# Row merging of the branch outputs moved to the Pool engine, with split first-sum DMAs on per-half semaphores and shifted gate and evacuation order

A Trainium2 kernel in raw Bass, reviewed for correctness before it was run.

## The reference

~~~python
import jax, jax.numpy as jnp
from jax import lax
import numpy as np
D_MODEL = 2048
BATCH = 1
SEQ = 512
DEPTH = 1
DEC_BATCH = 8
DEC_SEQ = 1
PAST_LEN = 2048
PAGE_SIZE = 128
N_HEADS = 16
N_KV_HEADS = 2
HEAD_DIM = 64
GROUP = N_HEADS // N_KV_HEADS
ATTN_WIDTH = N_HEADS * HEAD_DIM
KV_WIDTH = N_KV_HEADS * HEAD_DIM
WINDOW = 128
BLOCK = WINDOW
ROPE_THETA = 10000.0
CONV_WIDTH = D_MODEL // 2
CONV_K = 3
D_FF = 5632
PLE_DIM = 256
RMS_EPS = 1e-6
IN_COLS = ATTN_WIDTH + 2 * KV_WIDTH + 3 * CONV_WIDTH + 2 * D_MODEL
kernel_name = "hybrid_swa_sink_shortconv_convffn_step"
def rmsnorm(x, g):
    xf = x.astype(jnp.float32)
    y = xf * lax.rsqrt(jnp.mean(xf * xf, axis=-1, keepdims=True) + RMS_EPS)
    return (y * g.astype(jnp.float32)).astype(x.dtype)
def rope(x, pos):
    half = HEAD_DIM // 2
    inv = ROPE_THETA ** (-jnp.arange(half, dtype=jnp.float32) / half)
    ang = pos.astype(jnp.float32)[:, None] * inv[None, :]
    cos = jnp.cos(ang)[None, :, None, :]
    sin = jnp.sin(ang)[None, :, None, :]
    xf = x.astype(jnp.float32)
    x1, x2 = xf[..., :half], xf[..., half:]
    return jnp.concatenate([x1 * cos - x2 * sin, x2 * cos + x1 * sin], axis=-1).astype(x.dtype)
def causal_dwconv(u, prev, w):
    full = jnp.concatenate([prev.astype(u.dtype), u], axis=1)
    T = u.shape[1]
    out = w[0] * full[:, 0:T]
    for k in range(1, CONV_K):
        out = out + w[k] * full[:, k:k + T]
    return out, full[:, -(CONV_K - 1):]
def sink_attention(q, k, v, mask, sinks):
    scale = HEAD_DIM ** -0.5
    s = jnp.einsum('nbqkgd,nbckd->nbkgqc', q, k).astype(jnp.float32) * scale
    s = jnp.where(mask[None, :, None, None], s, -jnp.inf)
    sink = sinks.astype(jnp.float32).reshape(N_KV_HEADS, GROUP)[None, None, :, :, None, None]
    sink = jnp.broadcast_to(sink, s.shape[:-1] + (1,))
    pr = jax.nn.softmax(jnp.concatenate([s, sink], axis=-1), axis=-1)[..., :-1]
    return jnp.einsum('nbkgqc,nbckd->nbqkgd', pr.astype(v.dtype), v)
def window_attention_prompt(q, k, v, sinks):
    N, T = q.shape[:2]
    nb = T // BLOCK
    qb = q.reshape(N, nb, BLOCK, N_KV_HEADS, GROUP, HEAD_DIM)
    kb = k.reshape(N, nb, BLOCK, N_KV_HEADS, HEAD_DIM)
    vb = v.reshape(N, nb, BLOCK, N_KV_HEADS, HEAD_DIM)
    def with_prev(xb):
        prev = jnp.pad(xb[:, :-1], ((0, 0), (1, 0), (0, 0), (0, 0), (0, 0)))
        return jnp.concatenate([prev, xb], axis=2)
    qi = jnp.arange(BLOCK)[:, None]
    ci = jnp.arange(2 * BLOCK)[None, :]
    rel = BLOCK + qi - ci
    band = (rel >= 0) & (rel < WINDOW)
    blk = jnp.arange(nb)[:, None, None]
    mask = band[None] & ((blk > 0) | (ci >= BLOCK)[None])
    o = sink_attention(qb, with_prev(kb), with_prev(vb), mask, sinks)
    return o.reshape(N, T, ATTN_WIDTH)
def window_attention_sample(q, k, v, buf_k, buf_v, sinks):
    N, T = q.shape[:2]
    kf = jnp.concatenate([buf_k.astype(k.dtype), k], axis=1)
    vf = jnp.concatenate([buf_v.astype(v.dtype), v], axis=1)
    qpos = PAST_LEN + jnp.arange(T)
    kpos = PAST_LEN - WINDOW + jnp.arange(WINDOW + T)
    rel = qpos[:, None] - kpos[None, :]
    mask = ((rel >= 0) & (rel < WINDOW))[None]
    o = sink_attention(q.reshape(N, 1, T, N_KV_HEADS, GROUP, HEAD_DIM), kf[:, None], vf[:, None], mask, sinks)
    return o.reshape(N, T, ATTN_WIDTH), kf[:, -WINDOW:], vf[:, -WINDOW:]
def layer(x, p, pos, prev_k, prev_v, prev_conv, prev_ffn, w, prompt):
    (g_mix_pre, g_mix_post, g_ffn_pre, g_ffn_post, w_in, sinks, conv_w, w_attn_branch,
     w_conv_branch, b_gate, w_o, w_ffn_up, ffn_conv_w, ffn_conv_b, w_ffn_down, w_ple, w_ple_gate) = w
    N, T = x.shape[:2]
    h = rmsnorm(x, g_mix_pre)
    proj = h @ w_in
    splits = [ATTN_WIDTH, ATTN_WIDTH + KV_WIDTH, ATTN_WIDTH + 2 * KV_WIDTH,
              ATTN_WIDTH + 2 * KV_WIDTH + CONV_WIDTH, ATTN_WIDTH + 2 * KV_WIDTH + 2 * CONV_WIDTH,
              ATTN_WIDTH + 2 * KV_WIDTH + 3 * CONV_WIDTH, ATTN_WIDTH + 2 * KV_WIDTH + 3 * CONV_WIDTH + D_MODEL]
    q, k, v, cb, cc, cu, ga, gb = jnp.split(proj, splits, axis=-1)
    q = rope(q.reshape(N, T, N_HEADS, HEAD_DIM), pos)
    k = rope(k.reshape(N, T, N_KV_HEADS, HEAD_DIM), pos)
    v = v.reshape(N, T, N_KV_HEADS, HEAD_DIM)
    if prompt:
        a = window_attention_prompt(q, k, v, sinks)
        new_k, new_v = k[:, -WINDOW:], v[:, -WINDOW:]
        prev_conv = jnp.zeros((N, CONV_K - 1, CONV_WIDTH), x.dtype)
        prev_ffn = jnp.zeros((N, CONV_K - 1, D_FF), x.dtype)
    else:
        a, new_k, new_v = window_attention_sample(q, k, v, prev_k, prev_v, sinks)
    conv_out, new_conv = causal_dwconv(cc * cu, prev_conv, conv_w)
    b_out = cb * conv_out
    branch_a = a @ w_attn_branch
    branch_b = b_out @ w_conv_branch
    merged = jax.nn.sigmoid(ga + b_gate[0]) * branch_a + jax.nn.sigmoid(gb + b_gate[1]) * branch_b
    x = x + rmsnorm(merged @ w_o, g_mix_post)
    h2 = rmsnorm(x, g_ffn_pre)
    up, gt = jnp.split(h2 @ w_ffn_up, 2, axis=-1)
    uc, new_ffn = causal_dwconv(up, prev_ffn, ffn_conv_w)
    f = (jax.nn.gelu(uc + ffn_conv_b, approximate=True) * gt) @ w_ffn_down
    x = x + rmsnorm(f, g_ffn_post)
    x = x + jax.nn.sigmoid(x @ w_ple_gate) * (p @ w_ple)
    return x, new_k, new_v, new_conv, new_ffn
def setup_inputs(seed: int = 0) -> dict:
    key = jax.random.key(seed)
    ks = jax.random.split(key, 26)
    f32 = jnp.float32
    def nrm(k, shape, scale=1.0):
        return jax.random.normal(k, shape, f32) * scale
    def gain(k):
        return 1.0 + 0.05 * jax.random.normal(k, (DEPTH, D_MODEL), f32)
    return {
        "x_prompt": nrm(ks[0], (BATCH, SEQ, D_MODEL)),
        "x_sample": nrm(ks[1], (DEC_BATCH, DEC_SEQ, D_MODEL)),
        "state_attn_k": nrm(ks[2], (DEPTH, DEC_BATCH, WINDOW, N_KV_HEADS, HEAD_DIM)),
        "state_attn_v": nrm(ks[3], (DEPTH, DEC_BATCH, WINDOW, N_KV_HEADS, HEAD_DIM)),
        "state_conv": nrm(ks[4], (DEPTH, DEC_BATCH, CONV_K - 1, CONV_WIDTH)),
        "state_ffn_conv": nrm(ks[5], (DEPTH, DEC_BATCH, CONV_K - 1, D_FF)),
        "p_prompt": nrm(ks[6], (DEPTH, BATCH, SEQ, PLE_DIM)),
        "p_sample": nrm(ks[7], (DEPTH, DEC_BATCH, DEC_SEQ, PLE_DIM)),
        "norm_mix_pre": gain(ks[8]),
        "norm_mix_post": gain(ks[9]),
        "norm_ffn_pre": gain(ks[10]),
        "norm_ffn_post": gain(ks[11]),
        "w_in": nrm(ks[12], (DEPTH, D_MODEL, IN_COLS), D_MODEL ** -0.5),
        "attn_sinks": nrm(ks[13], (DEPTH, N_HEADS), 0.5),
        "conv_w": nrm(ks[14], (DEPTH, CONV_K, CONV_WIDTH), CONV_K ** -0.5),
        "w_attn_branch": nrm(ks[15], (DEPTH, ATTN_WIDTH, D_MODEL), ATTN_WIDTH ** -0.5),
        "w_conv_branch": nrm(ks[16], (DEPTH, CONV_WIDTH, D_MODEL), CONV_WIDTH ** -0.5),
        "b_gate": nrm(ks[17], (DEPTH, 2, D_MODEL), 0.02),
        "w_o": nrm(ks[18], (DEPTH, D_MODEL, D_MODEL), D_MODEL ** -0.5),
        "w_ffn_up": nrm(ks[19], (DEPTH, D_MODEL, 2 * D_FF), D_MODEL ** -0.5),
        "ffn_conv_w": nrm(ks[20], (DEPTH, CONV_K, D_FF), CONV_K ** -0.5),
        "ffn_conv_b": nrm(ks[21], (DEPTH, D_FF), 0.02),
        "w_ffn_down": nrm(ks[22], (DEPTH, D_FF, D_MODEL), D_FF ** -0.5),
        "w_ple": nrm(ks[23], (DEPTH, PLE_DIM, D_MODEL), PLE_DIM ** -0.5),
        "w_ple_gate": nrm(ks[24], (DEPTH, D_MODEL, D_MODEL), D_MODEL ** -0.5),
    }
def reference(x_prompt, x_sample, state_attn_k, state_attn_v, state_conv, state_ffn_conv,
              p_prompt, p_sample, norm_mix_pre, norm_mix_post, norm_ffn_pre, norm_ffn_post,
              w_in, attn_sinks, conv_w, w_attn_branch, w_conv_branch, b_gate, w_o,
              w_ffn_up, ffn_conv_w, ffn_conv_b, w_ffn_down, w_ple, w_ple_gate):
    pos_prompt = jnp.arange(SEQ, dtype=jnp.int32)
    pos_sample = PAST_LEN + jnp.arange(DEC_SEQ, dtype=jnp.int32)
    xp, xs = x_prompt, x_sample
    kp_l, vp_l, cp_l, fp_l = [], [], [], []
    ks_l, vs_l, cs_l, fs_l = [], [], [], []
    for i in range(DEPTH):
        w = (norm_mix_pre[i], norm_mix_post[i], norm_ffn_pre[i], norm_ffn_post[i], w_in[i],
             attn_sinks[i], conv_w[i], w_attn_branch[i], w_conv_branch[i], b_gate[i], w_o[i],
             w_ffn_up[i], ffn_conv_w[i], ffn_conv_b[i], w_ffn_down[i], w_ple[i], w_ple_gate[i])
        xp, kp, vp, cp, fp = layer(xp, p_prompt[i], pos_prompt, None, None, None, None, w, True)
        xs, kss, vss, css, fss = layer(xs, p_sample[i], pos_sample, state_attn_k[i], state_attn_v[i],
                                       state_conv[i], state_ffn_conv[i], w, False)
        kp_l.append(kp); vp_l.append(vp); cp_l.append(cp); fp_l.append(fp)
        ks_l.append(kss); vs_l.append(vss); cs_l.append(css); fs_l.append(fss)
    new_k_p = jnp.stack(kp_l, 0)
    new_v_p = jnp.stack(vp_l, 0)
    new_c_p = jnp.stack(cp_l, 0)
    new_f_p = jnp.stack(fp_l, 0)
    new_k_s = jnp.stack(ks_l, 0)
    new_v_s = jnp.stack(vs_l, 0)
    new_c_s = jnp.stack(cs_l, 0)
    new_f_s = jnp.stack(fs_l, 0)
    return (xp, xs, new_k_p, new_v_p, new_c_p, new_f_p, new_k_s, new_v_s, new_c_s, new_f_s)
_drawn_inputs = setup_inputs
def setup_inputs(seed=0):
    import zlib
    import numpy as np
    out = dict(_drawn_inputs(seed))
    spreads = {}
    factors = {'attn_sinks': 8.0, 'b_gate': 8.0, 'ffn_conv_b': 5.062}
    for name, (base, spread) in spreads.items():
        noise = np.random.default_rng([zlib.crc32(name.encode()), seed]).standard_normal(out[name].shape)
        drawn = base * np.exp(spread * noise) if base else spread * noise
        out[name] = __import__('jax').numpy.asarray(drawn.astype(out[name].dtype))
    for name, factor in factors.items():
        out[name] = (out[name] * factor).astype(out[name].dtype)
    return out
~~~

## The kernel before

This version passed the check below.

Parts that the change does not touch are left out, as marked.

~~~python
from contextlib import ExitStack
import concourse.bass as bass
from concourse import mybir
import numpy as np
P = 128
D = 2048
KD = D // P
TP, TS = 512, 8
T = TP + TS
HALF = T // 2
HD, NH, NKV, GRP = 64, 16, 2, 8
KA = NH * HD // P
FF = 5632
KF = FF // P
PLE = 256
KP = PLE // P
BLK = 128
NB = TP // BLK
EPS = 1e-6
SCALE = HD ** -0.5
KH = 8
U_Q, U_CONV, U_SIG = 2, 6, 18
U_BR = 32
U_AT = U_BR + KD // 2
U_O = U_AT + KD // 2
U_UP = U_O + KD // 2
U_DOWN = U_UP + KF
DOWN_NK = (8, 8, 6)
U_GATE = U_DOWN + 8 * 3
U_END = U_GATE + KD // 2
SETS = ((0, U_BR, 8), (U_O, 8, 8), (U_UP, KF, 8),
        (U_DOWN, 8, 8), (U_DOWN + 8, 8, 8), (U_DOWN + 16, 8, 6), (U_GATE, 8, 8))
NBR = 2 * KD
PLAIN = (0, U_UP, U_GATE)
CONV_H = 14 * U_BR + 7 * (U_AT - U_BR)
BR_H = 14 * U_BR + 7 * (U_O - U_BR)
PLE_H = BR_H + 14 * (U_UP - U_O)
NPH = 8
R_CONV = U_BR + 1
R_O = R_CONV + KD // 2
R_PLE = R_O + KD // 2
NR = R_PLE + 1 + U_END - U_UP
def kind(u):
    return "g" if u < U_Q or u >= U_SIG else "q" if u < U_CONV else "CuB"[(u - U_CONV) % 3]
def gate_of(u):
    return u if u < U_Q else u - U_SIG + U_Q
ATT = {U_CONV + 7: 0, U_CONV + 10: 1, **{U_SIG + n: n + 2 for n in range(14)}}
LAST = max(ATT)
def first_key(n):
    return BLK if n % 4 == 0 else 0
def step_of(n):
    return n % 4, n // 4
LATE_GATES = {U_AT + 1: KD - 2, U_AT + 3: KD - 1}
def gates_of(u):
    m = 2 * (u - U_BR)
    first = [m - 1] if u > U_BR and u != U_AT else []
    late = [LATE_GATES[u]] if u in LATE_GATES else []
    return first + late + ([m] if u not in (U_AT - 1, U_O) else [])
GATES = [m for u in range(U_BR, U_O + 1) for m in gates_of(u)]
GATE_AT = {m: p for p, m in enumerate(GATES)}
TURN = {u + 1: n for u, n in ATT.items() if u != LAST}
STORING = [u for u in range(U_BR) if kind(u) in "qgB"]
def stores_before(u):
    return sum(w < u and w % 2 == u % 2 for w in STORING)
def h_of(u, j, h=0):
    if u < U_BR:
        return 14 * u + 2 * j + h
    if u < U_O:
        return 14 * U_BR + 7 * (u - U_BR) + j
    return BR_H + 14 * (u - U_O) + 2 * j + h + (NPH if u >= U_UP else 0)
def r_of(u):
    if u < U_BR:
        return u + 1
# ... lines 74 to 82 left out
C_MIXPRE, C_MIXPOST, C_FFNPRE, C_FFNPOST = 0, KD, 2 * KD, 3 * KD
C_CONVW = 4 * KD
C_BGATE = C_CONVW + 3 * KA
C_FCONVW = C_BGATE + 2 * KD
C_FCONVB = C_FCONVW + 3 * KF
NCHAN = C_FCONVB + KF
def build(nc, sstream, x_in, p_in, chan_in, sinkp_in, sinks_in, cstate_in, fstate_in,
# ... lines 90 to 92 left out
    ALU, ACT, AX = mybir.AluOpType, mybir.ActivationFunctionType, mybir.AxisListType
    with ExitStack() as ctx:
# ... lines 95 to 102 left out
        XB = T * 4
        HB = KH * HALF * 4
# ... lines 105 to 114 left out
        s_raw = [[sub(f"s_raw{i}{q}", [P, KH * P]) for q in range(4)] for i in range(2)]
        s_one = sub("s_one", [P, KH * P])
        v_hi = sub("v_hi", [P, 4, 4 * P], f32r)
        v_lo = sub("v_lo", [P, 4, 4 * P], f32r)
# ... lines 119 to 126 left out
        SLOTS = ("11", "12", "21", "A", "E", "4", "6")
# ... lines 128 to 133 left out
        KC = KA // 2
# ... lines 135 to 167 left out
        SR = 3 * 32 + GRP
# ... lines 169 to 191 left out
        assert o[0] + HB <= r_g + KD * XB
        acc = [at(f"acc{i}", [P, 2, T], r_op + 3 * HB + i * (HB // 2)) for i in range(4)]
        assert 2 * XB == HB // 2
        last_forms = at("last_forms", [P, 3, HALF], r_g)
# ... lines 196 to 225 left out
        SPAN = 87
        SPANS = (0, SPAN, HALF - SPAN)
# ... lines 228 to 237 left out
        def scratch(name, shape):
            return nc.dram_tensor(name, shape, f32, kind="Internal").ap()
# ... lines 240 to 247 left out
        pair = [ctx.enter_context(nc.psum_tensor(f"pair{i}", [P, 2, 512], f32)) for i in range(4)]
# ... lines 249 to 255 left out
        def both(i):
            return pair[i][:, :, 0:HALF]
        def two(ap):
            return ap.rearrange("p (h t) -> p h t", h=2)
        def set_of(u):
# ... lines 261 to 273 left out
        def earlier(u, s=None):
            return sum(p <= (u if s is None else SETS[s][0]) for p in PLAIN)
        S_GATE = len(SETS) - 1
        def early_split(s):
# ... lines 278 to 281 left out
            return is_first(u) or is_second(u) and (not early_split(set_of(u)) or j == 6 and nk_of(u) < KH)
        def low_order(s):
            if s == 4:
                return 0, 1, 2, 6, 3, 4, 5
            return (0, 3, 1, 5, 2, 4, 6) if s == S_GATE else (0, 1, 2, 3, 4, 5, 6)
        def by_dma(u):
            return (2 <= u < U_CONV + 6 or u == U_SIG + 1 or U_BR <= u < U_O
                    or u > U_O and u not in PLAIN)
        def sums_of(u, h):
            if u < U_BR:
                return 2 * (u - earlier(u)) + h + 1
            if u < U_O:
                return sums_of(U_BR - 1, 1) + u - U_BR + 1
            return sums_of(U_O - 1, 0) + 2 * (u - U_O - earlier(u) + earlier(U_O)) + h + 1
        def summed(u):
            return sum(by_dma(w) for w in range(u + 1))
        def sum_ready_1(eng, u, h):
            if by_dma(u):
                eng.wait_ge(s1_dma, 32 * summed(u))
            else:
                eng.wait_ge(s1_done, 2 * sum(not by_dma(w) for w in range(1, u)) + h + 1)
        def split_of(units):
            return [(u, j, h) for u in units for j in range(7) if not in_fp32(u, j) for h in range(2)]
        SPLIT = [("first", i, 0) for i in range(8)] + split_of(range(U_BR))
        SPLIT += [(u, j, u % 2) for u in range(U_BR, U_O) for j in range(7)]
        SPLIT += split_of(range(U_O, U_UP))
        PLE_S = len(SPLIT)
        SPLIT += [("ple", i, 0) for i in range(NPH)]
        SPLIT += split_of(range(U_UP, U_END))
        place = {x: n for n, x in enumerate(SPLIT)}
        def s_of(u, j, h=0):
            return place[u, j, h]
        def rows_used(k):
# ... lines 315 to 320 left out
        def split_src(n):
            u, j, h = SPLIT[n]
            if u == "first":
                r, q = r_of(0), 2 * (j % 2) + j // 4
                return r, q, s_raw[r % 2][q][:, (j // 2 % 2) * 4 * P:(j // 2 % 2 + 1) * 4 * P]
            if u == "ple":
                r, q = R_PLE, j // 2
                return r, q, s_raw[r % 2][q][:, (j % 2) * 4 * P:(j % 2 + 1) * 4 * P]
            return r_of(u), {0: 0, 3: 1, 6: 3}.get(j), w_src(u, j, h)
        def w_src(u, j, h):
            raw = s_raw[r_of(u) % 2]
            src = (raw[0], s_one, raw[0], raw[1], raw[2], raw[1], raw[3])[j]
            n = nk_of(u) // 2 * P
            return src[:, h * n:(h + 1) * n]
        def x_tile(k):
            return raw4[:, 0:2, k, :] if k < KH else raw4[:, 2:4, k - KH, :]
        HOLDS = [("11", "12", t2, "21", "4", b22, "6")
                 for t2, b22 in (("E", "A"), ("E", "A"), ("E", "A"), ("E", "A"), ("E", "A"),
                                 ("E", "A"), ("A", "E"))]
        FORM_AT = {0: 0, 3: 1, 5: 2, 4: 3, 1: 4, 2: 5, 6: 6}
        CONV_FORM_AT = {0: 0, 1: 1, 3: 2, 5: 3, 2: 4, 4: 5, 6: 6}
# ... lines 342 to 345 left out
        def f_tile(t):
            c = min(t // 16, 2)
            upper, k = divmod(t - 16 * c, DOWN_NK[c])
            return bool(upper), k, 8 * c + k
        def uppers(t):
            return sum(f_tile(w)[0] for w in range(t))
        def lowers(t):
            return t - uppers(t)
        def halves(s, h):
            kh = SETS[s][2] // 2
            return slice(h * kh, (h + 1) * kh)
        def raw_of(s, j):
            if s == S_GATE and j in (0, 3, 5):
# ... lines 359 to 363 left out
        def lo_of(s, j):
            return slot_lo[HOLDS[s][j]]
        def slot_free(eng, s, j):
            if s == 1:
                eng.wait_ge(v_used, BR_H if j == 6 else CONV_H)
            elif s:
                before = HOLDS[s - 1].index(HOLDS[s][j])
                eng.wait_ge(v_used, h_of(SETS[s][0] - 1, before, 1) + 1)
        def sem(name):
            return ctx.enter_context(nc.semaphore(name))
# ... lines 374 to 376 left out
        X_PARTS = ((0, 1), (1, 2), (2, 4), (4, 6), (6, 8), (8, 10), (10, 12), (12, 14), (14, 16))
# ... lines 378 to 413 left out
        cf_stored = sem("cf_stored")
        gate_rdy = sem("gate_rdy")
        mask_ready = sem("mask_ready")
        wrapped = sem("wrapped")
        q_in = [sem(f"q_in{i}") for i in range(2)]
        sc_ready = sem("sc_ready")
        m_ready = sem("m_ready")
        e_ready = sem("e_ready")
        prob_ready = sem("prob_ready")
        pT_ready = sem("pT_ready")
        pT_out = sem("pT_out")
        pv_ready = sem("pv_ready")
        a_rdy = sem("a_rdy")
        af_rdy = sem("af_rdy")
        af_stored = sem("af_stored")
        br_hi_rdy = sem("br_hi_rdy")
        br_rdy = sem("br_rdy")
        g_rd = [sem(f"g_rd{i}") for i in range(4)]
        br_free = sem("br_free")
        merged_ready = sem("merged_ready")
        sq_h_rdy = sem("sq_h_rdy")
        sq_h_added = sem("sq_h_added")
        s_rdy = [[sem(f"s_rdy{i}{q}") for q in range(4)] for i in range(2)]
        s1_done = sem("s1_done")
        s1_dma = sem("s1_dma")
        s2_done = sem("s2_done")
        s3_done = sem("s3_done")
        s4_done = sem("s4_done")
        v_hi_rdy = sem("v_hi_rdy")
        v_lo_rdy = sem("v_lo_rdy")
        v_used = sem("v_used")
        t1_done = sem("t1_done")
        t2_done = sem("t2_done")
        t3_done = sem("t3_done")
        t4_done = sem("t4_done")
        o_hi_rdy = sem("o_hi_rdy")
        o_rdy = sem("o_rdy")
        r1_out = sem("r1_out")
        r2_out = sem("r2_out")
        r5_out = sem("r5_out")
        c11_out = sem("c11_out")
# ... lines 455 to 474 left out
        f_blocks = 2
        low_stored = sem("low_stored")
        up_stored = sem("up_stored")
        forms_rdy = sem("forms_rdy")
        op_in = [sem(f"op_in{i}") for i in range(7)]
        x2_stored = [sem(f"x2_stored{i}") for i in range(4)]
        pl_in = [sem(f"pl_in{i}") for i in range(2)]
        xx_in = [sem(f"xx_in{i}") for i in range(2)]
        sig_ready = sem("sig_ready")
        gated = sem("gated")
        x_out = sem("x_out")
        y_stored = [sem(f"y_stored{i}") for i in range(2)]
        copy_done = sem("copy_done")
        tail_out = sem("tail_out")
        def rows_merged(eng, rows):
            eng.wait_ge(merged_ready, rows)
        block = ctx.enter_context(nc.Block())
        @block.sync
        def _(sp):
            def load(r, parts=(2, 0, 1, 3)):
                nk = DOWN_NK[2] if r_of(U_DOWN + 16) <= r < r_of(U_GATE) else KH
                for q in parts:
                    if r - 2 == 0:
                        sp.wait_ge(kv_used, (8, 16, 8, 16)[q])
                    elif r - 2 == R_PLE:
                        sp.wait_ge(v_lo_rdy, PLE_S + 2 * q + 2)
                    elif r >= 2:
                        w, j = unit_of(r - 2), (5, 5, 4, 6)[q]
                        if w in PLAIN:
                            sp.wait_ge(v_used, h_of(w, 0) + (6, 14, 6, 14)[q])
                        elif in_fp32(w, j):
                            sp.wait_ge(v_used, h_of(w, j, 1) + 1)
                        else:
                            sp.wait_ge(v_lo_rdy, s_of(w, j, 1) + 1)
                    sp.dma_start(s_raw[r % 2][q][:, 0:nk * P], sstream[r, q, :, 0:nk * P])\
                      .then_inc(s_rdy[r % 2][q], 16)
            def kv_piece(q, a, b, done):
                c = slice(a % KH * P, (a % KH + b - a) * P)
                sp.dma_start(s_raw[0][q][:, c], sstream[0, q, :, c]).then_inc(done, 16)
            for i, (a, b) in enumerate(X_PARTS):
                sp.dma_start(x_raw[:, a:b, :], x_in[:, a:b, :]).then_inc(x_part[i], 16)
                for q in (a // KH, 2 + a // KH):
                    if i == 0:
                        kv_piece(q, 0, 2, kv_first)
                    elif i > 1:
                        kv_piece(q, a, b, s_rdy[0][q] if b % KH == 0 else x_part[i])
            load(1, (0, 2, 3, 1))
# ... lines 522 to 530 left out
            def h_store(u):
                if u < 0 or kind(u) in "Cu":
                    return
                if kind(u) == "q":
                    sp.wait_ge(rope_done, 2 * (u - U_Q) + 2)
                    dram = q_scr[:, 2 * (u - U_Q):2 * (u - U_Q) + 2, :]
                elif kind(u) == "B":
                    m = (u - U_CONV) // 3
                    sp.wait_ge(cf_rdy, 4 * m + 4)
# ... lines 540 to 560 left out
            for u in range(U_BR - 1):
                h_store(u - 1)
                load(r_of(u) + 2)
            u = U_BR - 1
            h_store(u - 1)
# ... lines 566 to 573 left out
            cf_load(2, 3)
            load(r_of(u) + 2, (2,))
            product_done(u, 3)
            cf_load(4)
            load(r_of(u) + 2, (0, 1))
            product_done(u, 4)
            cf_load(5, 6)
            sp.wait_ge(af_stored, 32 * 3)
            g_load(0)
            g_load(1)
            load(r_of(u) + 2, (3,))
            h_store(u)
            product_done(u, 6)
# ... lines 587 to 591 left out
            def next_gate(p):
                if p + 4 < NBR:
                    sp.wait_ge(br_free, p + 1)
                    g_load(p + 4)
            def gates_done(u):
                here = 0 if u in (U_AT - 1, U_AT) else len(gates_of(u)) - 1
                return sum(len(gates_of(w)) for w in range(U_BR, u)) + here if u > U_BR else 0
            for u in range(U_BR, U_O):
                if u == U_BR + 2:
# ... lines 601 to 609 left out
                if u % 2:
                    load(r_of(u) + 2)
            PIECES = (("11", 0, 0), ("12", 0, 1), ("21", 1, 0), ("22", 1, 1))
            def x_piece(u, dram, n, slot):
# ... lines 614 to 640 left out
            for u in range(U_O, U_O + 7):
                load(r_of(u) + 2)
            u = U_UP - 1
            x_piece(u, x_in, 0, "11")
            sp.dma_start(p_raw[:, :, :], p_in).then_inc(p_ready, 16)
            x_piece(u, x_in, 1, "12")
            load(r_of(u) + 2, (2,))
            x_piece(u, x_in, 2, "21")
            load(r_of(u) + 2, (0, 1))
            x_piece(u, x_in, 3, "A")
            load(r_of(u) + 2, (3,))
            def x_store(c):
                sp.wait_ge(xn_rdy, 4 * c + 4)
# ... lines 654 to 662 left out
            x_store(3)
            load(r_of(U_UP) + 1)
            ple_store(2)
            ple_store(3)
# ... lines 667 to 750 left out
        def _(pe):
# ... lines 752 to 898 left out
            def plain_unit(s, also={}):
# ... lines 900 to 909 left out
                for k in range(nk * 2):
                    if s == 2:
                        pe.wait_ge(u_rdy, min(k + 1, KD - 2))
                    elif k >= 2:
                        pe.wait_ge(xn_rdy, KD + k + 3)
# ... lines 915 to 1126 left out
        def _(act):
# ... lines 1128 to 1288 left out
            def second_unit(s, evac):
                u = SETS[s][0] + 1
                nxt = s_of(u + 1, 0)
                for i in range(14):
                    evac(u, i)
                    if s == 2:
                        if i in (1, 3, 5):
                            o_high(s, 2 + i // 2)
                        if i in (6, 7):
                            o_high(s, i - 1)
                    elif s == 0:
                        if i in (0, 3, 4, 6, 12):
                            o_high(s, {0: 2, 3: 3, 4: 4, 6: 5, 12: 6}[i])
                    elif u - 1 in PLAIN:
                        if i == 1:
                            o_high(s, 5)
# ... lines 1305 to 1467 left out
                act.wait_ge(op_in[j], 32)
                act.wait_ge(v_used, h_of(U_AT - 1, j - 5) + 1 if j >= 5 else h_of(U_BR - 1, 6, 1) + 1)
                nc.scalar.activation(af_hi[j][:, :, :], af_raw[j][:, :, :], ACT.Copy).then_inc(br_hi_rdy, 1)
            def branch_outs(u):
                m = 2 * (u - U_BR)
                if u < U_AT:
                    return x_tile(m)[:, 0, :], x_tile(m)[:, 1, :], x_tile(m + 1)[:, 0, :], x_tile(m + 1)[:, 1, :]
                d = acc[u % 4]
                return d[:, 0, 0:HALF], d[:, 0, HALF:T], d[:, 1, 0:HALF], d[:, 1, HALF:T]
            def branch_unit(u):
                n = s_of(u, 0, u % 2)
                d11, d12, d21, d22 = branch_outs(u)
                for j in range(7):
                    if j == 0:
                        if u >= U_AT + 4:
                            act.wait_ge(merged_ready, 2 * (u - U_AT - 3))
                        copied(u, 0, d11, r1_out)
                        if u == U_BR:
                            cf_high(5)
                    if j == 1:
                        copied(u, 1, d22, r5_out)
                    if j == 2:
                        copied(u, 2, d12, r2_out)
                    if j == 6:
                        fourth(u, d21)
                    if u < U_O - 1 or j < 3:
                        v_high(n + j + 4)
                    if u == U_BR and j == 0:
                        cf_high(6)
                    if u == U_BR and j in (3, 4):
                        sigmoid_g(U_BR - 1, j - 3)
# ... lines 1499 to 1510 left out
            def ple_evac(t):
# ... lines 1512 to 1515 left out
                if t < 4:
                    act.wait_ge(v_used, h_of(U_UP - 1, 6, 1) + 1)
                nc.scalar.activation(two(ple_sb[:, t, :]), both((3, 1, 0)[t % 3]), ACT.Copy)\
                  .then_inc(ple_free, 1)
            def square_x(n):
# ... lines 1521 to 1529 left out
            def raw_row(n):
                act.wait_ge(xn_rdy, n + 1)
                nc.scalar.activation(x_tile(n), two(y_sb[:, n, :]), ACT.Copy,
                                     scale=chan[:, C_FFNPRE + n:C_FFNPRE + n + 1]).then_inc(u_rdy, 1)
            def ple_out(t):
# ... lines 1535 to 1653 left out
        def _(dve):
# ... lines 1655 to 1700 left out
            def h_row(k):
                dve.wait_ge(x_lo_rdy, k + 1)
                dve.wait_ge(kv_used, k + 1)
                dve.tensor_tensor(x_tile(k), x_tile(k), two(rstd[:, :]), ALU.mult).then_inc(h_rdy, 1)
            def states():
                dve.wait_ge(tab_ready, 16 * 7)
# ... lines 1707 to 1905 left out
            def quarter(u, q, h):
                n = nk_of(u) // 2 * P
                return s_raw[r_of(u) % 2][q][:, h * n:(h + 1) * n]
            def loaded(u, *qs):
                for q in qs:
                    dve.wait_ge(s_rdy[r_of(u) % 2][q], 16 * (r_of(u) // 2 + 1))
            def s1(u, h):
                if u >= U_END:
                    return
                loaded(u, 2, 3)
                if u:
# ... lines 1917 to 1919 left out
                    if u - 1 not in PLAIN:
                        dve.wait_ge(s2_done, sums_of(u - 1, last))
                if by_dma(u):
                    return
                dve.tensor_tensor(w_src(u, 1, h), quarter(u, 2, h), quarter(u, 3, h), ALU.add)\
# ... lines 1925 to 2019 left out
            def h2_row(k):
                rows_done(U_UP, k)
                dve.tensor_tensor(x_tile(k), x_tile(k), two(rstd[:, :]), ALU.mult).then_inc(h2_rdy, 1)
            def early_unit(s, evac):
                u = SETS[s][0]
# ... lines 2025 to 2041 left out
                    o_low(s, 6)
                    v_low(nxt - 2)
                    v_low(nxt - 1)
                    evac(u, 9)
                    o_low(s, 3)
                    both_halves(s3, u + 1)
                    v_low(nxt)
                    v_low(nxt + 1)
                    evac(u, 11)
                    both_halves(s2, u + 1)
                    v_low(nxt + 2)
                    v_low(nxt + 3)
                    evac(u, 13)
                    return
                o_low(s, 3)
                v_low(nxt)
                v_low(nxt + 1)
                evac(u, 9)
                both_halves(s3, u + 1)
                v_low(nxt + 2)
                v_low(nxt + 3)
                evac(u, 11)
                both_halves(s2, u + 1)
                evac(u, 13)
            def plain_unit(s):
                u = SETS[s][0]
                if s == 0:
                    both_halves(s1, u + 1)
                    both_halves(t2, s)
                    both_halves(s3, u + 1)
                    return
                if s == 2:
                    for k in range(KH):
# ... lines 2075 to 2135 left out
            def unit(u, evac, last):
# ... lines 2137 to 2144 left out
                for i in range(14):
# ... lines 2146 to 2157 left out
                    if u == 2 and i in (1, 4):
                        o_low(0, 5 + i // 4)
                    elif u == U_UP + 2 and i in (2, 6):
                        o_low(2, {2: 4, 6: 5}[i])
                    elif u == U_UP + 2 and i == 8:
                        o_low(2, 6, (0,))
                    elif u == U_GATE + 2 and i == 5 or u == U_DOWN + 18 and i == 1:
                        o_low(set_of(u), 6)
                    if i in (4, 5):
# ... lines 2167 to 2362 left out
            def conv_gated(m):
                u = U_BR + m // 2
                for e in ((c11_out, c12_out), (c22_out, c21_out))[m % 2]:
                    dve.wait_ge(e, u + 1)
                p = GATE_AT[m]
                dve.wait_ge(g_rd[p % 4], 16 * (p // 4 + 1))
                dve.scalar_tensor_tensor(out=x_tile(m), in0=two(g_in[p % 4][:, :]), scalar=1.0, in1=x_tile(m),
                                         op0=ALU.add, op1=ALU.mult).then_inc(br_free, 1)
            def attention_gated(m):
                u = U_AT + m // 2
                for e in ((c11_out, c12_out), (c22_out, c21_out))[m % 2]:
                    dve.wait_ge(e, u + 1)
                p = GATE_AT[KD + m]
                dve.wait_ge(g_rd[p % 4], 16 * (p // 4 + 1))
                row = acc[u % 4][:, m % 2, :]
                dve.scalar_tensor_tensor(out=row, in0=g_in[p % 4][:, :], scalar=1.0, in1=row,
                                         op0=ALU.add, op1=ALU.mult).then_inc(br_free, 1)
            def merge(m):
                dve.wait_ge(br_free, GATE_AT[KD + m] + 1)
                dve.tensor_tensor(x_tile(m), x_tile(m), two(acc[(U_AT + m // 2) % 4][:, m % 2, :]), ALU.add)\
                   .then_inc(merged_ready, 1)
            def branch_gated(m):
                if m < KD:
# ... lines 2386 to 2388 left out
            def branch_unit(u):
                n, h = s_of(u, 0, u % 2), u % 2
                m = 2 * (u - U_BR)
                if u < U_AT:
                    d11, d12, d22 = x_tile(m)[:, 0, :], x_tile(m)[:, 1, :], x_tile(m + 1)[:, 1, :]
                else:
                    d = acc[u % 4]
                    d11, d12, d22 = d[:, 0, 0:HALF], d[:, 0, HALF:T], d[:, 1, HALF:T]
                for j in range(7):
                    if j in (3, 4, 5) and (u > U_BR or j > 4):
                        sums(u, 2 * j + 1, d11, d12, d22)
                    if j == 0:
                        s4(u, h)
                        if u not in (U_BR, U_AT):
                            branch_gated(m - 1)
                    if j == 1 and u > U_AT:
                        merge(2 * (u - U_AT) - 1)
                    if j == 4 and u + 1 < U_O:
                        s2(u + 1, 1 - h)
                    if j == 2 and u in LATE_GATES:
                        branch_gated(LATE_GATES[u])
                    if j == 5 and u != U_AT - 1:
                        branch_gated(m)
                    if j == 6 and u >= U_AT:
                        merge(2 * (u - U_AT))
                    if U_BR + 3 <= u < U_AT and j == 6:
                        af_low(u - U_BR - 3)
                    if u < U_O - 1 or j < 3:
                        v_low(n + j + 4)
                    if u == U_BR and j in (0, 1):
                        cf_low(5 + j)
                    if u == U_BR and j == 4:
                        sums(u, 7, d11, d12, d22)
                    if u == U_BR and j == 2:
                        sums(u, 9, d11, d12, d22)
                    if j == 2 and u + 1 < U_O:
                        loaded(u + 1, 2)
                        s3(u + 1, 1 - h)
                    if u == U_BR + 1 and j in (3, 4, 5, 6):
                        attention_form(3, {3: 1, 4: 2, 5: 4, 6: 6}[j])
                    if u == U_AT and j in (1, 2):
                        af_low(4 + j)
                    if u == U_AT + 2 and j == 6:
                        t1(1, 0)
                    if u == U_AT + 4 and j == 6:
                        t1(1, 1)
                    if u == U_O - 2 and j == 6:
                        t2(1, 0)
                    if u == U_O - 1 and j == 4:
                        both_halves(s1, U_O)
                        both_halves(s3, U_O)
            for u in range(U_BR, U_O):
                branch_unit(u)
            attention_gated(KD - 1)
            merge(KD - 1)
            rows_merged(dve, KD)
            def wo_evac(u, i):
                y_evac(False, True)(u, i)
                if u == U_UP - 1 and i == 9:
                    p_low()
            by(1, wo_evac)
            def new_x(gain, turn, after={}):
                def product(k):
# ... lines 2452 to 2454 left out
                def add(k):
# ... lines 2456 to 2458 left out
                    dve.wait_ge(xu_rdy, KD * turn + k + 1)
                    dve.tensor_tensor(two(y_sb[:, k, :]), two(y_sb[:, k, :]), x_tile(k), ALU.add)\
                       .then_inc(xn_rdy, 1)
                product(0)
# ... lines 2463 to 2470 left out
            def last_x():
# ... lines 2472 to 2481 left out
                def half_add(k, h):
                    row = y_sb[:, k, h * HALF:(h + 1) * HALF]
                    dve.tensor_tensor(row, row, x_tile(k)[:, h, :], ALU.add).then_inc(xn_rdy, 1)
                def product(k):
                    dve.scalar_tensor_tensor(out=two(y_sb[:, k, :]), in0=two(y_sb[:, k, :]), scalar=gain(k),
                                             in1=both(2), op0=ALU.mult, op1=ALU.mult).then_inc(xu_rdy, 1)
                def add(k):
# ... lines 2489 to 2491 left out
                    dve.wait_ge(xu_rdy, KD + k + 1)
                    dve.tensor_tensor(two(y_sb[:, k, :]), two(y_sb[:, k, :]), x_tile(k), ALU.add)\
                       .then_inc(xn_rdy, 1)
                token_invert(1)
# ... lines 2496 to 2524 left out
            def late_row(n):
                dve.wait_ge(xn_rdy, n + 1)
                dve.tensor_scalar(x_tile(n), two(y_sb[:, n, :]), chan[:, C_FFNPRE + n:C_FFNPRE + n + 1],
                                  None, ALU.mult).then_inc(u_late, 1)
            def square_add(i):
# ... lines 2530 to 2571 left out
            def f_out(t):
# ... lines 2573 to 2582 left out
                if t == 0:
                    for c in (0, 1):
                        dve.wait_ge(x_stored[c], 16)
                elif uppers(t):
                    dve.wait_ge(up_stored, 48 * uppers(t))
                dst = fo if upper else f_low[:, k, :, :]
# ... lines 2589 to 2704 left out
        def _(pool):
# ... lines 2706 to 2709 left out
            def add_first_sum(u):
                if u in PLAIN:
                    return
                n = nk_of(u) * P
                w = u - 2 if u - 1 in PLAIN else u - 1
                if in_fp32(w, 1):
                    pool.wait_ge(v_used, h_of(w, 1, 1) + 1)
                else:
                    pool.wait_ge(v_lo_rdy, s_of(w, 1, 1) + 1)
                pool.wait_ge(s2_done, sums_of(w, 1))
                if summed(u - 1):
                    pool.wait_ge(s1_dma, 32 * summed(u - 1))
                pool.dma_start(s_one[:, 0:n], sstream[r_of(u), 2, :, 0:n]).then_inc(s1_dma, 16)
                pool.wait_ge(s1_dma, 32 * summed(u) - 16)
                pool.dma_start(s_one[:, 0:n], sstream[r_of(u), 3, :, 0:n], accum_op=ALU.add).then_inc(s1_dma, 16)
            def add_conv_sum(u):
                w, h = max(u - 2, U_BR - 1), u % 2
                c = slice(h * 4 * P, (h + 1) * 4 * P)
                pool.wait_ge(v_lo_rdy, s_of(w, 1, h) + 1)
                pool.wait_ge(s2_done, sums_of(w, h))
                pool.wait_ge(s1_dma, 32 * summed(u - 1))
                pool.dma_start(s_one[:, c], sstream[r_of(u), 2, :, c]).then_inc(s1_dma, 16)
                pool.wait_ge(s1_dma, 32 * summed(u) - 16)
                pool.dma_start(s_one[:, c], sstream[r_of(u), 3, :, c], accum_op=ALU.add).then_inc(s1_dma, 16)
            def half_turn(r):
                u = U_Q + r // 2
                if r < KA:
                    for n in ((c11_out, c12_out), (c22_out, c21_out))[r % 2]:
                        pool.wait_ge(n, u + 1)
                    src = d_h[u % 2][:, r % 2, :]
                else:
                    src = k_in
                if r >= 2:
                    pool.wait_ge(rope_done, r - 1)
                for to, of in ((0, 32), (32, 0), (64, 96), (96, 64)):
                    pool.dma_start(rope_s[r % 2][to:to + 32, :], src[of:of + 32, :])\
                        .then_inc(rope_in[r % 2], 16)
            add_first_sum(2)
            for u in range(U_Q, U_CONV):
# ... lines 2749 to 2775 left out
                               q_scr[:, 2 * w:2 * w + 2, blk * BLK:(blk + 1) * BLK])\
                    .then_inc(q_in[n % 2], 16)
            for i in range(2):
                pool.wait_ge(h_stored[i], 16 * stores_before(U_CONV + i))
            pool.dma_start(before[:, :], mask_in[:, 0, :]).then_inc(mask_ready, 16)
            pool.dma_start(half_of[:, :, :], mask_in[:, 1:3, :]).then_inc(mask_ready, 16)
            q_load(0)
            q_load(1)
            for n in range(16):
                if n + 2 < 16:
                    pool.wait_ge(sc_ready, 2 * n + 2)
                    q_load(n + 2)
                if n == 2:
                    add_first_sum(U_SIG + 1)
                if n == 14:
                    add_conv_sum(U_BR)
                    add_conv_sum(U_BR + 1)
                if n % 4 == 3:
                    w = n // 4
                    if w == 3:
                        add_conv_sum(U_BR + 2)
                        add_conv_sum(U_BR + 3)
                    pool.wait_ge(af_rdy, 4 * w + 4)
                    pool.dma_start(af_scr[0:4, :, w, :].rearrange("n p t -> p n t"),
                                   aw.rearrange("p r (h t) -> p (r h) t", h=2)).then_inc(af_stored, 16)
                    pool.dma_start(af_scr[4:7, :, w, :].rearrange("n p t -> p n t"),
                                   (last_forms if w == 3 else cv_forms)[:, 0:3, :]).then_inc(af_stored, 16)
            for u in range(U_BR + 4, U_O):
                add_conv_sum(u)
            for u in range(U_O + 1, U_UP):
                add_first_sum(u)
            pool.wait_ge(u_rdy, KD - 2)
            pool.wait_ge(u_late, 2)
            for c in (2, 3):
                pool.wait_ge(x_stored[c], 16)
            for z in fzb:
                pool.memset(z[:, 0:2], 0.0).then_inc(pool_set, 1)
            add_first_sum(U_UP + 1)
            add_first_sum(U_UP + 2)
            pool.wait_ge(f_ready, 1)
            pool.memset(sq_acc[:, :, :], 0.0).then_inc(sq_h_added, 1)
            for u in range(U_UP + 3, U_END):
                add_first_sum(u)
def kernel(**inputs):
# ... lines 2820 to 2829 left out
    def quads(w1, w2, k1, k2):
        nk, nt = len(k1), w1.shape[1] // P
        out = np.zeros((nt, 4, P, KH * P), f)
        for n, (w, k) in enumerate(((w1, k1), (w1, k2), (w2, k1), (w2, k2))):
            rows = np.concatenate([w[P * b:P * b + P] for b in k])
            out[:, n, :, :nk * P] = (rows.reshape(nk, P, nt, P).transpose(2, 1, 0, 3)
                                     .reshape(nt, P, nk * P))
        return out
# ... lines 2838 to 2857 left out
    sparts.append(pairs_of(v["w_ple_gate"][0]))
    sstream = np.concatenate(sparts)
    def fmajor(a):
        return a.T.reshape(a.shape[1] // P, P, a.shape[0]).transpose(1, 0, 2)
# ... lines 2862 to 2883 left out
    rots = np.stack([np.tile(np.cos(ang), (4, 1)),
                     np.tile(np.concatenate([-np.sin(ang), np.sin(ang)]), (2, 1))]).astype(f)
    qi, ci = np.arange(BLK)[:, None], np.arange(BLK)[None, :]
    mask = np.stack([np.where(ci > qi, -1e30, 0.0), qi > ci, qi <= ci], 1)
    feeds = dict(
        sstream=sstream, x=x, p=p, chan=chan, sinkp=sinkp, sinks=sinks,
        cstate=state(v["state_conv"][0], KA), fstate=state(v["state_ffn_conv"][0], KF),
        kcache=ks[:, 1:].transpose(2, 0, 1), vcache=vs[:, 1:].transpose(1, 0, 2),
# ... lines 2892 to 2899 left out
    for name, a in feeds.items():
        arrays[f"in_{name}"] = np.ascontiguousarray(a)
        args.append(nc.dram_tensor(f"in_{name}", list(a.shape), mybir.dt.from_np(a.dtype),
                                   kind="ExternalInput").ap())
    for name, shape in outs.items():
        args.append(nc.dram_tensor(f"out_{name}", list(shape), mybir.dt.float32,
# ... lines 2906 to 2924 left out
~~~

## The change

The change takes fourteen of the sixteen merge additions off the Vector engine. The otherwise lightly loaded Pool engine adds the gated attention rows to the conv rows, and completion is tracked by a new `merged_pool` semaphore behind `rows_merged`. The DMA-built first sums of the branch units are cut into a load and an accumulate, with one semaphore per half of `s_one`, so the two halves no longer serialise and Pool can fit its additions between them. The two late conv gates move one unit later, and one evacuation of the first output-projection unit goes ahead of the next unit's first two split pieces.

~~~diff
--- before.py
+++ after.py
@@ -49,9 +49,9 @@
 def first_key(n):
     return BLK if n % 4 == 0 else 0
 def step_of(n):
     return n % 4, n // 4
-LATE_GATES = {U_AT + 1: KD - 2, U_AT + 3: KD - 1}
+LATE_GATES = {U_AT + 2: KD - 2, U_AT + 4: KD - 1}
 def gates_of(u):
     m = 2 * (u - U_BR)
     first = [m - 1] if u > U_BR and u != U_AT else []
     late = [LATE_GATES[u]] if u in LATE_GATES else []
@@ -293,11 +293,13 @@
             if u < U_O:
                 return sums_of(U_BR - 1, 1) + u - U_BR + 1
             return sums_of(U_O - 1, 0) + 2 * (u - U_O - earlier(u) + earlier(U_O)) + h + 1
         def summed(u):
-            return sum(by_dma(w) for w in range(u + 1))
+            return sum(by_dma(w) for w in range(u + 1) if not U_BR <= w < U_O)
         def sum_ready_1(eng, u, h):
-            if by_dma(u):
+            if U_BR <= u < U_O:
+                eng.wait_ge(s1_pair[u % 2], 32 * ((u - U_BR) // 2 + 1))
+            elif by_dma(u):
                 eng.wait_ge(s1_dma, 32 * summed(u))
             else:
                 eng.wait_ge(s1_done, 2 * sum(not by_dma(w) for w in range(1, u)) + h + 1)
         def split_of(units):
@@ -425,8 +427,9 @@
         pv_ready = sem("pv_ready")
         a_rdy = sem("a_rdy")
         af_rdy = sem("af_rdy")
         af_stored = sem("af_stored")
+        merged_pool = sem("merged_pool")
         br_hi_rdy = sem("br_hi_rdy")
         br_rdy = sem("br_rdy")
         g_rd = [sem(f"g_rd{i}") for i in range(4)]
         br_free = sem("br_free")
@@ -435,8 +438,9 @@
         sq_h_added = sem("sq_h_added")
         s_rdy = [[sem(f"s_rdy{i}{q}") for q in range(4)] for i in range(2)]
         s1_done = sem("s1_done")
         s1_dma = sem("s1_dma")
+        s1_pair = [sem(f"s1_pair{i}") for i in range(2)]
         s2_done = sem("s2_done")
         s3_done = sem("s3_done")
         s4_done = sem("s4_done")
         v_hi_rdy = sem("v_hi_rdy")
@@ -486,9 +490,11 @@
         y_stored = [sem(f"y_stored{i}") for i in range(2)]
         copy_done = sem("copy_done")
         tail_out = sem("tail_out")
         def rows_merged(eng, rows):
-            eng.wait_ge(merged_ready, rows)
+            eng.wait_ge(merged_pool, min(rows, KD - 2))
+            if rows > KD - 2:
+                eng.wait_ge(merged_ready, rows - KD + 2)
         block = ctx.enter_context(nc.Block())
         @block.sync
         def _(sp):
             def load(r, parts=(2, 0, 1, 3)):
@@ -1479,9 +1485,9 @@
                 d11, d12, d21, d22 = branch_outs(u)
                 for j in range(7):
                     if j == 0:
                         if u >= U_AT + 4:
-                            act.wait_ge(merged_ready, 2 * (u - U_AT - 3))
+                            rows_merged(act, 2 * (u - U_AT - 3))
                         copied(u, 0, d11, r1_out)
                         if u == U_BR:
                             cf_high(5)
                     if j == 1:
@@ -2053,11 +2059,14 @@
                     v_low(nxt + 3)
                     evac(u, 13)
                     return
                 o_low(s, 3)
+                if s == 1:
+                    evac(u, 9)
                 v_low(nxt)
                 v_low(nxt + 1)
-                evac(u, 9)
+                if s != 1:
+                    evac(u, 9)
                 both_halves(s3, u + 1)
                 v_low(nxt + 2)
                 v_low(nxt + 3)
                 evac(u, 11)
@@ -2400,18 +2409,16 @@
                     if j == 0:
                         s4(u, h)
                         if u not in (U_BR, U_AT):
                             branch_gated(m - 1)
-                    if j == 1 and u > U_AT:
-                        merge(2 * (u - U_AT) - 1)
                     if j == 4 and u + 1 < U_O:
                         s2(u + 1, 1 - h)
                     if j == 2 and u in LATE_GATES:
                         branch_gated(LATE_GATES[u])
                     if j == 5 and u != U_AT - 1:
                         branch_gated(m)
-                    if j == 6 and u >= U_AT:
-                        merge(2 * (u - U_AT))
+                    if j == 6 and u == U_O - 1:
+                        merge(KD - 2)
                     if U_BR + 3 <= u < U_AT and j == 6:
                         af_low(u - U_BR - 3)
                     if u < U_O - 1 or j < 3:
                         v_low(n + j + 4)
@@ -2428,12 +2435,15 @@
                         attention_form(3, {3: 1, 4: 2, 5: 4, 6: 6}[j])
                     if u == U_AT and j in (1, 2):
                         af_low(4 + j)
                     if u == U_AT + 2 and j == 6:
+                        rows_merged(dve, 4)
                         t1(1, 0)
                     if u == U_AT + 4 and j == 6:
+                        rows_merged(dve, KH)
                         t1(1, 1)
                     if u == U_O - 2 and j == 6:
+                        rows_merged(dve, KH + 4)
                         t2(1, 0)
                     if u == U_O - 1 and j == 4:
                         both_halves(s1, U_O)
                         both_halves(s3, U_O)
@@ -2721,17 +2731,19 @@
                     pool.wait_ge(s1_dma, 32 * summed(u - 1))
                 pool.dma_start(s_one[:, 0:n], sstream[r_of(u), 2, :, 0:n]).then_inc(s1_dma, 16)
                 pool.wait_ge(s1_dma, 32 * summed(u) - 16)
                 pool.dma_start(s_one[:, 0:n], sstream[r_of(u), 3, :, 0:n], accum_op=ALU.add).then_inc(s1_dma, 16)
-            def add_conv_sum(u):
+            def first_part(u):
                 w, h = max(u - 2, U_BR - 1), u % 2
                 c = slice(h * 4 * P, (h + 1) * 4 * P)
                 pool.wait_ge(v_lo_rdy, s_of(w, 1, h) + 1)
                 pool.wait_ge(s2_done, sums_of(w, h))
-                pool.wait_ge(s1_dma, 32 * summed(u - 1))
-                pool.dma_start(s_one[:, c], sstream[r_of(u), 2, :, c]).then_inc(s1_dma, 16)
-                pool.wait_ge(s1_dma, 32 * summed(u) - 16)
-                pool.dma_start(s_one[:, c], sstream[r_of(u), 3, :, c], accum_op=ALU.add).then_inc(s1_dma, 16)
+                pool.dma_start(s_one[:, c], sstream[r_of(u), 2, :, c]).then_inc(s1_pair[h], 16)
+            def second_part(u):
+                h = u % 2
+                c = slice(h * 4 * P, (h + 1) * 4 * P)
+                pool.wait_ge(s1_pair[h], 32 * ((u - U_BR) // 2) + 16)
+                pool.dma_start(s_one[:, c], sstream[r_of(u), 3, :, c], accum_op=ALU.add).then_inc(s1_pair[h], 16)
             def half_turn(r):
                 u = U_Q + r // 2
                 if r < KA:
                     for n in ((c11_out, c12_out), (c22_out, c21_out))[r % 2]:
@@ -2787,22 +2799,38 @@
                     q_load(n + 2)
                 if n == 2:
                     add_first_sum(U_SIG + 1)
                 if n == 14:
-                    add_conv_sum(U_BR)
-                    add_conv_sum(U_BR + 1)
+                    first_part(U_BR)
+                    first_part(U_BR + 1)
+                    second_part(U_BR)
+                    second_part(U_BR + 1)
                 if n % 4 == 3:
                     w = n // 4
                     if w == 3:
-                        add_conv_sum(U_BR + 2)
-                        add_conv_sum(U_BR + 3)
+                        first_part(U_BR + 2)
+                        second_part(U_BR + 2)
+                        first_part(U_BR + 3)
+                        second_part(U_BR + 3)
                     pool.wait_ge(af_rdy, 4 * w + 4)
                     pool.dma_start(af_scr[0:4, :, w, :].rearrange("n p t -> p n t"),
                                    aw.rearrange("p r (h t) -> p (r h) t", h=2)).then_inc(af_stored, 16)
                     pool.dma_start(af_scr[4:7, :, w, :].rearrange("n p t -> p n t"),
                                    (last_forms if w == 3 else cv_forms)[:, 0:3, :]).then_inc(af_stored, 16)
+            def add_rows(u):
+                for m in (2 * (u - U_AT), 2 * (u - U_AT) + 1):
+                    pool.wait_ge(br_free, GATE_AT[KD + m] + 1)
+                    pool.tensor_tensor(x_tile(m), x_tile(m), two(acc[u % 4][:, m % 2, :]), ALU.add)\
+                        .then_inc(merged_pool, 1)
+            first_part(U_BR + 4)
             for u in range(U_BR + 4, U_O):
-                add_conv_sum(u)
+                second_part(u)
+                if u - 3 >= U_AT:
+                    add_rows(u - 3)
+                if u + 1 < U_O:
+                    first_part(u + 1)
+            add_rows(U_O - 3)
+            add_rows(U_O - 2)
             for u in range(U_O + 1, U_UP):
                 add_first_sum(u)
             pool.wait_ge(u_rdy, KD - 2)
             pool.wait_ge(u_late, 2)
~~~

## The check

The check is the build for the chip, then a run in the instruction-level simulator with its race detector on. The run must end, and the outputs must be finite and agree with the reference within bounds. The ways it can end:

A. it passes
B. a data race: two accesses to the same memory (SBUF, PSUM or DRAM) that nothing orders, a PSUM bank conflict among them
C. a semaphore race: a wait that different increments can meet, or an increment or clear that is not ordered with a wait and can change what the wait sees
D. deadlock or hang: instructions wait on each other for ever, whether the build finds the cycle, the simulator stops, or the run times out
E. NaN or inf turns up in an output or on the way
F. wrong values: finite, but they differ from the reference by more than the check allows
G. a read of memory that was never written or still holds another tile's data, or an access out of bounds
H. the build refuses the kernel: no space, an operand or instruction that the hardware rules do not allow, or a check of the builder such as low-precision accumulation
I. the chip stops the program with an error

## The review, before the run

Numbers used: U_BR=32, U_AT=40, U_O=48, KD=16.

**Gate order.** The new `GATES` puts 16 at p=14, 17 and 18 at 15 and 16, then 19, 14, 20 at 17 to 19. Next come 21 and 22, then 23, 15, 24 at 22 to 24, and 25 to 31 at their own numbers. The Vector engine issues exactly this order: j=0, the late gate at j=2, the gate at j=5. The load for p waits for `br_free` ≥ p−3. Gate 14 (p=18, unit 42) needs p=14, done in unit 40. Gate 15 (p=23, unit 44) needs p=19, done in unit 42. No load waits for a later gate.

**Merging on Pool.** `add_rows(u)` waits for `br_free` ≥ `GATE_AT[KD + m] + 1`. All `br_free` increments come from the Vector engine in order. Conv gate m always has a smaller p, so both operands are ready. Calls cover units 40 to 44 inside the loop, then 45 and 46, giving 14 increments. The Vector engine merges rows 14 and 15. `rows_merged(KD)` therefore asks for 14 and 2, which match.

**Reuse of `acc`.** At unit u ≥ 44 the Scalar engine calls `rows_merged(act, 2 * (u - U_AT - 3))`. Unit 44 waits for rows 0 and 1, the last users of `acc[0]`; unit 47 waits for rows 6 and 7, the last users of `acc[3]`. Scalar copies start all four quadrants. The Vector `sums` update three of them afterwards, so Pool's reads are ordered before those writes too.

**Early forms.** `t1(1, 0)`, `t1(1, 1)` and `t2(1, 0)` lose the cover of the `br_free` waits in the Vector merges. They gain waits for 4, 8 and 12 rows. With four-row halves these match rows 0–3, 4–7 and 8–11.

**Cycles through Pool.**
- Rows 0–3, awaited at unit 42 j=6, need gate 19 (unit 42 j=0) and `first_part(44)`. The latter needs the low split of (42,1) and `s2(42)`, both from unit 41 j=4.
- Rows 0–7, awaited at unit 44 j=6, need gate 23 (unit 44 j=0) and `first_part(46)` (unit 43 j=4).
- Rows 0–11, awaited at unit 46 j=6, need gate 27 (unit 46 j=0).
- Scalar waits at units 44 to 47 need gates 17, 19, 21 and 23, all produced earlier.

**First-sum DMAs.** Each unit adds 16+16 to `s1_pair[u % 2]`. `second_part` waits for 32k+16 and consumers for 32(k+1). The DMA page of the Trainium skill warns about two DMAs in flight on one semaphore. Here `first_part(u)` waits for `v_lo_rdy` and `s2_done` of unit u−2. Those uses follow that unit's `sum_ready_1`, so its accumulate has landed. The interleaved `first_part(U_BR)` and `first_part(U_BR + 1)` write disjoint halves on separate semaphores.

**Old counter.** `summed` now omits the branch units. `summed(48)` is 11 (units 2–11 and 19), so unit 49 waits for 352 and then 368, which is what arrives. Its ordering after the branch DMAs runs through the Vector `s1(48)` and `s2_done`.

**Pool addition.** Both inputs and the output are SBUF tiles viewed as [128, 2, 260]. The GPSIMD page gives each core its own partitions, and these rows are disjoint, so no cross-core hazard arises. The arithmetic is the same fp32 addition.

**Evacuation order.** For s=1, `evac(u, 9)` precedes `v_low(nxt)`. Product 9 belongs to unit 48 and that split to unit 49, so PE does not need it first. The Scalar engine's first four pieces for unit 49 reuse ring slots from unit 47, so it need not block on them.

**Least trust.** Hidden lines could still wait on `merged_ready` directly with a count above 2, which would hang. The `rows_merged` helper and the converted Scalar wait argue against it. The hidden Scalar part of unit 48 is next, then any write over `acc` that relied on Vector order. Vector writes of the next set's remaining forms follow `rows_merged(dve, KD)`.

Chances: A 77%, B 8%, C 3%, D 7%, E 0.5%, F 2%, G 1%, H 1%, I 0.5%.

Forecast: A

## The result

The version passed the check. It also gave the right result on a Trainium2 chip.

## Why

The figures are U_BR=32, U_AT=40, U_O=48, U_UP=56 and KD=16. The version passed the simulator with its race detector and gave the right result on a Trainium2 chip. The slips below were not run.

**Operands of the Pool additions.** `add_rows` reads a conv row and a gated row, both finished by the Vector engine. The line `pool.wait_ge(br_free, GATE_AT[KD + m] + 1)` orders both. Every `br_free` increment comes from the Vector engine in program order. The gate of conv row m also stands at a lower position than gate KD + m. Rows 0 to 13 are added on Pool, giving 14 increments of `merged_pool`. Rows 14 and 15 give the two increments of `merged_ready`. `rows_merged(dve, KD)` asks for exactly 14 and 2. If row 14 had also been added on Pool, the wait for 2 on `merged_ready` would never have been met.

**Readers that lost program order.** **Readers that lost their cover.** Before the change the Vector engine merged rows itself, and `t1(1, 0)` stood behind the `br_free` wait of the merge of row 4, which covered the merges of rows 0 to 3. Now `rows_merged(dve, 4)`, `rows_merged(dve, KH)` and `rows_merged(dve, KH + 4)` stand in front of the three early forms. At those places the old code had merged 5, 9 and 13 rows, and `halves` gives four-row slices, so 4, 8 and 12 are enough if the forms read rows 0–3, 4–7 and 8–11; their bodies are left out, and the pass agrees. Without one of these waits, a form would read `x_tile` rows with nothing ordering it after Pool's write.

**Reuse of `acc`.** Unit 44 writes `acc[0]`, which unit 40 used. `rows_merged(act, 2 * (u - U_AT - 3))` asks for 2 rows there and for 8 at unit 47. Left on `merged_ready`, the wait for 2 at unit 44 would stand before both remaining increments. Those come from the Vector engine at the end of unit 47 and after it, and depend on Scalar's later copies. That would be a deadlock.

**The lag of three units on Pool.** In trip u Pool does `second_part(u)`, then `add_rows(u - 3)`, then `first_part(u + 1)`. Two edges bound the lag:
- With lag 0, `add_rows(43)` would stand before `first_part(44)` in Pool's code and wait for gate 23, at unit 44 j=0 on the Vector engine. Vector's low split of (44,1) stands earlier, at unit 43 j=4, and needs the sum that starts with `first_part(44)`. That is a cycle.
- With lag 5, `add_rows(41)` would stand after `first_part(46)`, which needs the Vector split of (44,1) at unit 43 j=4. Vector would be held earlier, at unit 42 j=6, waiting for rows 2 and 3.

With lag 3, the latest steps that rows 0 to 3 need are gate 19 (unit 42 j=0) and the two parts of unit 44, whose first part needs unit 41 j=4. Both lie before the wait.

**First sums on `s1_pair`.** Each semaphore counts one half of `s_one`, with 32 per unit. Units 32 and 33 wait on unit 31, with their semaphores still at 0. From unit 34 on, `first_part(u)` waits on `v_lo_rdy` and `s2_done` for unit u−2, whose uses come after that unit's full 32. So `32 * ((u - U_BR) // 2) + 16` can only be met by the load just issued. On the old single counter, with its wait for the previous unit dropped, issuing `first_part(U_BR)` and `first_part(U_BR + 1)` back to back would have let the wrong load meet the wait. `summed` leaves out the branch units, so `summed(48)` is 11 and unit 49's waits of 352 and 368 match what arrives.

**Gate order.** `GATES` is built from `LATE_GATES`, and `branch_unit` uses the same table. Moving the two late gates therefore moves loads and uses together.

**Not settled.** The evacuation moved for `s == 1` depends partly on lines left out. That it is safe is shown by the pass rather than derived. No run shows whether the shifts of the late gates and of that evacuation were needed for correctness or only for speed.

## On a chip

A simulator pass leaves open what depends on real timing: how Pool's additions share SBUF ports with Vector instructions that have two SBUF inputs, and when each of a DMA's engines lands its data. This rests on the SBUF and DMA pages of the Trainium skill. Here the chip run also gave the right result, on the one version that was run.

## The review in hindsight

The forecast was right. The step that decided it was the list under "Cycles through Pool". It placed the new waits of the Vector and Scalar engines in their own code order, then checked that the gates Pool must pass beforehand, and for the first two Vector waits the `first_part` too, come from an earlier step. For rows 0 to 11 and for the Scalar waits it named gates alone. The count of 14 and 2 for `rows_merged(KD)` closed the other obvious way to hang, and the argument through unit u−2 closed the semaphore race on `s1_pair`.

One step was thinner than it reads. "Product 9 belongs to unit 48 and that split to unit 49, so PE does not need it first" explains why the old order was not required. It does not fully show that the new order is safe, because what `evac` and `v_low` wait for there stands mostly in lines left out. The review did rank the hidden Scalar part of unit 48 among its doubts. The bullet on rows 0 to 3 also names `first_part(44)` but not `second_part(44)`, which Pool issues before that addition as well. It waits only for its own load, so the conclusion stands.

## What to carry to other kernels

When work moves from one in-order engine to another, list every reader and every later writer whose order rested on the old engine alone, here on its own waits, and check that each has gained a wait with the right count. Then write down the new engine's sequence and check that whatever it must pass before each increment comes earlier than the wait for it; a lag that is too short or too long can close a cycle. When DMAs begin to overlap, give each buffer half its own semaphore, and check that its previous round has fully landed and been read before the next load is issued.
